# A change to a kernel

A Trainium2 kernel in raw Bass. Each change is traced through the code before it is run; then its result is given, and at the end why.

## The inputs

From the reference program:

~~~python
D_MODEL = 2048
BATCH = 1
SEQ = 256
DEPTH = 1
DEC_BATCH = 8
DEC_SEQ = 4
PAST_LEN = 256
PAGE_SIZE = 128
MIX_WIDTH = D_MODEL
A_WIDTH = MIX_WIDTH // 2
HEAD_DIM = 128
A_HEADS = A_WIDTH // HEAD_DIM
A_KV_HEADS = 2
IDX_HEADS = 16
IDX_DIM = 64
TOPK_MAX = 256
ATT_BLOCK = 128
NUM_BUCKETS = 32
MAX_DISTANCE = 128
B_WIDTH = MIX_WIDTH // 4
B_HEADS = 4
B_DV = B_WIDTH // B_HEADS
B_DK = B_DV // 2
GATE_RANK = 16
GATE_TEMP = 16.0
GLA_CHUNK = 64
C_WIDTH = MIX_WIDTH - A_WIDTH - B_WIDTH
C_GROUPS = 4
C_GROUP_DIM = C_WIDTH // C_GROUPS
GMLP_CHUNK = 128
FF_DIM = ((8 * D_MODEL // 3 + 255) // 256) * 256
PLE_DIM = 256
EPS = 1e-6
PROJ_SIZES = (A_HEADS * HEAD_DIM, A_KV_HEADS * HEAD_DIM, A_KV_HEADS * HEAD_DIM,
              IDX_HEADS * IDX_DIM, IDX_DIM, IDX_HEADS,
              B_HEADS * B_DK, B_HEADS * B_DK, B_WIDTH, GATE_RANK, B_WIDTH,
              C_WIDTH, C_WIDTH)
PROJ_TOTAL = sum(PROJ_SIZES)
kernel_name = "hybrid_dsa_gla_gmlp_decode_step"
~~~

The reference program's inputs, by name, type and shape:

~~~text
x_prompt: float32 [1, 256, 2048]
x_sample: float32 [8, 4, 2048]
cache_k: float32 [1, 20, 128, 2, 128]
cache_v: float32 [1, 20, 128, 2, 128]
cache_idx_k: float32 [1, 20, 128, 64]
state_gla: float32 [1, 8, 4, 64, 128]
page_table: int32 [8, 2]
p_prompt: float32 [1, 1, 256, 256]
p_sample: float32 [1, 8, 4, 256]
g_mix: float32 [1, 2048]
w_in: float32 [1, 2048, 5216]
q_norm_g: float32 [1, 128]
k_norm_g: float32 [1, 128]
rel_bias: float32 [32, 8]
w_gate_b: float32 [1, 16, 256]
b_gate_b: float32 [1, 256]
g_out_b: float32 [1, 128]
g_v_c: float32 [1, 512]
w_spatial: float32 [1, 4, 128, 128]
b_spatial: float32 [1, 4, 128]
w_out: float32 [1, 2048, 2048]
g_ffn: float32 [1, 2048]
w_ffn_gate: float32 [1, 2048, 5632]
w_ffn_up: float32 [1, 2048, 5632]
w_ffn_down: float32 [1, 5632, 2048]
g_ple: float32 [1, 2048]
w_ple_gate: float32 [1, 2048, 2048]
w_ple_proj: float32 [1, 256, 2048]
~~~

## The kernel

This version passes the check below. Parts that the changes do not touch are left out, as marked.

~~~python
from contextlib import ExitStack, contextmanager
import numpy as np
import concourse.bass as bass
from concourse import mybir
F32 = mybir.dt.float32
F32R = mybir.dt.float32r
I32 = mybir.dt.int32
U32 = mybir.dt.uint32
ALU = mybir.AluOpType
ACT = mybir.ActivationFunctionType
AX = mybir.AxisListType
P = 128
D = 2048
KT = D // P
SEQ, NB, NS = 256, 8, 4
TS = NB * NS
T = SEQ + TS
HD, NH, NG = 128, 8, 2
# ... lines 19 to 23 left out
BH, BDK, BDV, RANK = 4, 64, 128, 16
FF, PLE = 5632, 256
EPS = 1e-6
GATE_TEMP = 16.0
NBUCKET, MAXDIST = 32, 128
ROW_Q, ROW_RB, ROW_UC, ROW_K, ROW_V, ROW_KI, ROW_KD, ROW_QI = 0, 8, 12, 16, 18, 20, 21, 22
ROW_QB, ROW_KB, ROW_VB, ROW_VC = 30, 32, 34, 38
# ... lines 31 to 37 left out
N_OUT = D // P
# ... lines 39 to 42 left out
NSLOT = 4
GK = KT + PLE // P
NEG, MARK, TOP, BIG = -3.0e38, float(np.float32(-3.39e38)), 3.0e38, 1.0e30
DMAX = PAST + NS - 1
NDIST = 388
# ... lines 48 to 103 left out
    71: [("vn_nat", 0)],
    72: [("spatial", 0)],
    73: [("past", 0)],
    74: [("gate_rows", 0), ("outputs", 0)],
    76: [("out_norm", 0), ("gelu_u", 0)],
    77: [("state_s", 0)],
    78: [("gelu_u", 1)],
    79: [("state_s", 1), ("first_rows", 0)],
    80: [("gelu_u", 2)],
# ... lines 113 to 119 stand in the diff
        out[name] = (rows, at, cols)
        at += cols
    return out, at
def constants():
    where, total = const_columns()
    c = np.zeros((P, total), np.float32)
    def put(name, a):
        rows, at, cols = where[name]
        c[:rows, at:at + cols] = np.asarray(a, np.float32).reshape(rows, cols)
    p = np.arange(P)
    put("ident", np.eye(P))
    s, t = p[:, None], p[None, :]
    put("lev", np.stack([(s // (2 * L) == t // (2 * L)) & (s % (2 * L) < L) & (t % (2 * L) >= L)
                         for L in LEVELS], 1))
    put("tril", s <= t)
    b, i = np.arange(TS) // NS, np.arange(TS) % NS
    same = b[:, None] == b[None, :]
    put("wsm", (s // NS == t // NS) & (s <= t))
    scan = np.ones((P, T))
    scan[:, 0] = 0
    scan[:, SEQ::NS] = 0
    put("scan", scan)
    z, e, j, tq = p // 64, p % 64 // 32, p % 32 // NS, p % NS
    put("e16", p[:, None] == (2 * j + e)[None, :])
    put("wbm", ((b[None, None, :] == 2 * np.arange(NB // 2)[None, :, None] + z[:, None, None])
                & (i[None, None, :] == tq[:, None, None])) * (ID ** -0.5 * IH ** -0.5))
    adm = same & (i[None, :] <= i[:, None])
    put("adm", np.tile(adm, (4, 1)))
    put("admneg", np.tile(np.where(adm, 0.0, NEG), (4, 1)))
    rb, rt, rh = np.arange(P) // 32, np.arange(P) % 32 // NH, np.arange(P) % NH
    pb, pi, own = p % TS // NS, p % NS, p // TS == p % TS // (2 * NS)
    put("ex", np.stack([own[:, None] & (pb[:, None] == (4 * x + rb)[None, :]) & (pi[:, None] == rt[None, :])
                        for x in range(2)], 1) * BIG)
    put("eb", (p[:, None] < 2 * TS) & (p[:, None] % TS == (rt * NH + rh)[None, :]))
    put("blk", (p % TS // NS)[:, None] == np.arange(NB)[None, :])
    dist = np.maximum(DMAX - np.arange(NDIST), 0)
    half = NBUCKET // 2
# ... lines 157 to 163 stand in the diff
        self.eng, self.sem, self.n = eng, sem, 0
    def __call__(self, ins):
        self.n += 1
        ins.then_inc(self.sem, 1)
        self.eng.wait_ge(self.sem, self.n)
    @contextmanager
    def each(self, i, count, per):
        base, k = self.n, [0]
        def link(ins):
            k[0] += 1
            ins.then_inc(self.sem, 1)
            self.eng.wait_ge(self.sem, i * per + (base + k[0]))
        yield link
        assert k[0] == per, (k[0], per)
        self.n = base + per * count
def build_layer(nc, a, o):
    es = ExitStack()
    with es:
        def sb(name, shape, dt=F32, ctx=es):
            return ctx.enter_context(nc.sbuf_tensor(name, shape, dt))
        sems = {}
        def S(name):
            if name not in sems:
                sems[name] = es.enter_context(nc.semaphore(name))
            return sems[name]
        RW = 9 * P
        raw = sb("w_raw", [P, NSLOT, RW])
        whi = sb("w_hi", [P, NSLOT, RW], F32R)
        wlo = sb("w_lo", [P, NSLOT, RW], F32R)
# ... lines 193 to 195 left out
        gains = sb("gains", [P, 3, KT])
# ... lines 197 to 199 left out
        sq_hi = sb("sq_hi", [P, 2 * T], F32R, ctx=sq_ctx)
        sq_lo = sb("sq_lo", [P, 2 * T], F32R, ctx=sq_ctx)
# ... lines 202 to 205 left out
        tmp1, tmp2, tmp3 = tmp[:, 0, :], tmp[:, 1, :], tmp[:, 2, :]
        epsc = sb("epsc", [P, 1])
        epsw = sb("epsw", [P, 1])
        x_hi = sb("x_hi", [P, KT, T], F32R)
        x_lo = sb("x_lo", [P, KT, T], F32R)
# ... lines 211 to 214 left out
        proj = sb("proj", [P, N_ROWS, T], ctx=proj_ctx)
        def beneath(name, shape):
            with ExitStack() as own:
                return sb(name, shape, F32R, ctx=own)
        choice_r = beneath("choice_r", [P, 3 * P])
        where, n_const = const_columns()
        consts = sb("consts", [P, n_const], ctx=proj_ctx)
        C = {n: consts[0:r, at:at + cols] for n, (r, at, cols) in where.items()}
        bias_p = sb("bias_p", [P, NH, SEQ], ctx=proj_ctx)
        bias_r = beneath("bias_r", [P, T])
        bias_s = sb("bias_s", [P, T], ctx=proj_ctx)
        bias_n = sb("bias_n", [2 * TS, NS], ctx=proj_ctx)
        vnat = sb("vnat", [P, 3, NG * HD], ctx=proj_ctx)
        wi_n = sb("wi_n", [P, 2, IH], ctx=proj_ctx)
        sc = sb("sc", [P, 2, SEQ], ctx=proj_ctx)
        top8 = sb("top8", [P, 8], ctx=proj_ctx)
        chosen_s = beneath("chosen_s", [P, T])
        sc_s = sb("sc_s", [P, T + 7], ctx=proj_ctx)
        top8s = sb("top8s", [P, 8], ctx=proj_ctx)
        sm = sb("sm", [P, 20], ctx=proj_ctx)
        wgb = sb("wgb", [P, 256], ctx=proj_ctx)
        lg2 = sb("lg2", [P, 4, T], ctx=proj_ctx)
        la, lsp = lg2[:, 0:2, :], lg2[:, 2:4, :]
        bc = sb("bc", [P, 2, T], ctx=proj_ctx)
        dd = sb("dd", [P, 2, 2, T], ctx=proj_ctx)
        ebs = sb("ebs", [P, 2, TS], ctx=proj_ctx)
        qes = sb("qes", [P, 2, NB, 32], ctx=proj_ctx)
        att = sb("att", [P, 2, 4, P], ctx=proj_ctx)
        att_c = sb("att_c", [P, 2, 2, P], ctx=proj_ctx)
        att_s = sb("att_s", [P, BH * TS], ctx=proj_ctx)
        ix_ctx = ExitStack()
        rl = [sb(f"rl{tt}", [P, 4, P * (tt + 1)], ctx=ix_ctx) for tt in range(2)]
        rl_s = sb("rl_s", [P, NB // 2, T], ctx=ix_ctx)
# ... lines 248 to 254 stand in the diff
        soft_s = sb("soft_s", [P, T + 3 * P], ctx=proj_ctx)
        proj_ctx.close()
        x_f = proj[:, 0:KT, :]
        SQ = ROW_QI + 3
        qk = proj[:, ROW_QI:ROW_QI + 8, :].rearrange("p (z n r) t -> p z n r t", z=2, n=2)
        qe, ke = qk[:, 0], qk[:, 1]
        kdm = proj[:, ROW_QI:ROW_QI + 2, :].rearrange("p a t -> p (a t)")[:, 0:NB * BDK]\
            .rearrange("p (b n) -> p b n", b=NB)
        prob, pt = soft[:, 0:NR * SEQ], soft[:, NR * SEQ:2 * NR * SEQ]
# ... lines 264 to 270 left out
        def rows(first, last):
            return proj[:, first:last, :].rearrange("p a t -> p (a t)")
# ... lines 273 to 275 left out
        s0 = [rows(r, r + 4)[:, 0:8 * BDV].rearrange("p (b r v) -> p b r v", b=4, r=2) for r in (ROW_K, ROW_VC)]
# ... lines 277 to 287 left out
        n_hi = sb("n_hi", [P, KT, T], F32R)
        h = sb("h", [P, KT, T])
        n_lo = sb("n_lo", [P, KT, T], F32R)
# ... lines 291 to 294 left out
        out_hi = [m0_hi[:, k, :] if k < M0 else m_hi[:, k, :] for k in range(KT)]
        out_lo = [m0_lo[:, k, :] if k < M0 else m_lo[:, k, :] for k in range(KT)]
        p_hi = m_hi[:, 2:4, :]
        p_lo = m_lo[:, 0:2, :]
        acc = es.enter_context(nc.psum_tensor("acc", [P, 2, 512], F32))
        px = es.enter_context(nc.psum_tensor("px", [P, 6, 512], F32))
        table = nc.dram_tensor("bias_table", [NH, NCOPY, NDIST], F32, kind="Internal").ap()
        halves = (KT // 2, KT // 2)
        phases = [("in", N_IN, halves, a["w_in"], 0), ("out", N_OUT, halves, a["w_out"], 0)]
        for hf in range(HALVES):
            phases += [(f"up{hf}", 2 * FH, halves, a["w_gu"], hf * 2 * FH),
                       (f"down{hf}", N_OUT, (6, 5, 6, 5), a["w_down"], hf * 2 * N_OUT)]
        phases += [("ple", N_OUT, (GK // 2, GK // 2), a["w_ple"], 0)]
        stream, tile0, g0, n_tiles = {}, {}, 0, 0
        for name, n, parts, src, first in phases:
            stream[name] = (g0, n, parts, src, first)
            tile0[name] = n_tiles
            g0 += n * len(parts)
            n_tiles += n
        following = {x[0]: y[0] for x, y in zip(phases, phases[1:])}
        loaded = [S(f"w_loaded{s}") for s in range(NSLOT)]
        def chunk(name, i, c):
            g0, n, parts, src, first = stream[name]
            per, in_row = 2 * len(parts), min(len(parts), 2)
            if isinstance(i, int) and i * per + c >= n * len(parts):
                return chunk(following[name], 0, i * per + c - n * len(parts))
            part = c % len(parts)
            row, k0 = i * (per // in_row) + (first + c // in_row), sum(parts[:part])
            if name == "in":
                row = SOURCE[row]
            return i * per + (g0 + c), (g0 + c) % NSLOT, row, k0, parts[part], i * (per // NSLOT) + (g0 + c) // NSLOT, src
        def exists(name, i, c):
            g0, n, parts, src, first = stream[name]
            return name in following or not isinstance(i, int) or i * 2 * len(parts) + c < n * len(parts)
        def load_chunk(sp, name, i, c):
            G, slot, row, k0, kt, nth, src = chunk(name, i, c)
            at = k0 % (src.shape[2] // P)
            merged = src is a["w_in"] and row == MISC_TILE
            if not isinstance(G, int) or G >= NSLOT:
                sp.wait_ge(S("w_lo_done"), G - (NSLOT - 1))
            if merged:
                dst = raw[:, slot, 0:kt * P].rearrange("p (k n) -> p k n", n=P)
                low, high = [src[r, :, at * P:(at + kt) * P].rearrange("p (k n) -> p k n", n=P) for r in (MISC_TILE, KI_TILE)]
                sp.dma_start(dst[:, :, 0:ID], low[:, :, 0:ID]).then_inc(S(f"misc_loaded{slot}"), 16)
                sp.dma_start(dst[:, :, ID:P], high[:, :, ID:P]).then_inc(loaded[slot], 16)
                return
            sp.dma_start(raw[:, slot, 0:kt * P], src[bass.ds(row, 1), :, at * P:(at + kt) * P].rearrange("o p n -> (o p) n"))\
                .then_inc(loaded[slot], 16)
        def load_phase(sp, name):
            g0, n, parts, src, first = stream[name]
            with sp.Fori(0, n // 2) as i:
                for c in range(2 * len(parts)):
                    load_chunk(sp, name, i, c)
        def split_hi(act, name, i, c):
# ... lines 349 to 352 left out
            if not isinstance(G, int) or G >= NSLOT:
                act.wait_ge(S("w_used"), G - (NSLOT - 1))
# ... lines 355 to 367 left out
        def tile_done(name, i, j):
            g0, n, parts, src, first = stream[name]
            return i * (2 * len(parts)) + (g0 + (j + 1) * len(parts))
        def paced_round(eng, name, split, evict, i):
            n_parts = len(stream[name][2])
            for j in range(2):
                for q in range(n_parts):
                    if q == n_parts - 1:
                        evict(i, j)
                    if exists(name, i, j * n_parts + q + NSLOT):
                        split(eng, name, i, j * n_parts + q + NSLOT)
        def paced(eng, name, split, evict, start=0):
            rounds_ = stream[name][1] // 2
            with eng.Fori(start, rounds_ - 1) as i:
                paced_round(eng, name, split, evict, i)
            paced_round(eng, name, split, evict, rounds_ - 1)
        def row_of(ap, k):
            return ap[k] if isinstance(ap, list) else ap[:, k, :]
        def products(out, slot, k0, kt, m_hi_, m_lo_, first=True, last=True, at=0):
            for k in range(kt):
                w_h = whi[:, slot, (at + k) * P:(at + k + 1) * P]
                w_l = wlo[:, slot, (at + k) * P:(at + k + 1) * P]
                nc.tensor.matmul(out, w_h, row_of(m_hi_, k0 + k), start=first and k == 0, stop=False)
                nc.tensor.matmul(out, w_h, row_of(m_lo_, k0 + k), start=False, stop=False)
                ins = nc.tensor.matmul(out, w_l, row_of(m_hi_, k0 + k), start=False, stop=last and k == kt - 1)
            return ins
# ... lines 394 to 399 left out
        def do(stages, half):
            for stage, arg in TIMETABLE.get(half, ()):
                if stage in stages:
                    stages[stage](arg)
        def norm_sums(n):
            bank = 0 if n < 5 else 2
            return px[:, bank:bank + 2, :].rearrange("p b t -> p (b t)")
        levels = [P] + LEVELS
        def index_bank(tt):
# ... lines 409 to 414 stand in the diff
        def blocks(ap, n):
            L, w = levels[n], (T if levels[n] <= NS // 2 else SEQ)
            v = ap[:, :, 0:w].rearrange("p r (b l) -> p r b l", l=2 * L)
            return v[:, :, :, 0:L], v[:, :, :, L:2 * L], w // (2 * L), L
        @block.sync
        def _(sp):
            for k0, k1, parts in BEGIN:
                sp.dma_start(x_f[:, k0:k1, :], a["xT"][:, k0:k1, :]).then_inc(S(f"x_loaded{k0}"), 16)
                for t, c in parts:
                    sp.dma_start(quarter(raw, t, c), a["w_in"][SOURCE[t], :, 4 * c * P:4 * (c + 1) * P])\
                        .then_inc(loaded[2 * (c // 2) + t] if c % 2 else S(f"w_quarter{t}{c}"), 16)
            sp.dma_start(small[:, 0:9], a["small"]).then_inc(S("small_loaded"), 16)
# ... lines 427 to 433 stand in the diff
                load_chunk(sp, "in", c // NSLOT, c % NSLOT)
                if c == 3 * NSLOT + 1:
                    sp.wait_ge(S("acc_read"), kept(ROW_KI))
                    sp.dma_start(proj[0:ID, ROW_KD, :], proj[ID:P, ROW_KI, :]).then_inc(S("ki_copied"), 16)
            load_phase(sp, "out")
            for hf in range(HALVES):
                load_phase(sp, f"up{hf}")
                if hf == 0:
                    sp.dma_start(p_f[:, :, :], a["pT"]).then_inc(S("p_loaded"), 16)
                load_phase(sp, f"down{hf}")
            load_phase(sp, "ple")
            for m0, m1 in ((0, 8), (8, 12), (12, 14), (14, 15)):
                sp.wait_ge(S("y_ready"), m1)
                sp.dma_start(o["yT"][:, m0:m1, :], h[:, m0:m1, :]).then_inc(S("y_stored"), 16)
            for c, done, n in ((0, S("y_first"), 1), (T // 2, S("y_ready"), N_OUT)):
                sp.wait_ge(done, n)
                sp.dma_start(o["yT"][:, N_OUT - 1, c:c + T // 2], h[:, N_OUT - 1, c:c + T // 2]).then_inc(S("y_stored"), 16)
            sp.wait_ge(S("y_stored"), 16 * 6)
        @block.gpsimd
        def _(pool):
            link = Steps(pool, S("pool_step"))
            nc.gpsimd.memset(epsc[:, :], EPS)
            nc.gpsimd.memset(ones[:, :], 1.0).then_inc(S("ones_ready"), 1)
# ... lines 457 to 462 stand in the diff
            nc.gpsimd.dma_start(pages[:, :], a["pages"]).then_inc(S("pages_loaded"), 16)
            pool.wait_ge(S("pages_loaded"), 16)
            def page(b, n):
                return pool.value_load(pages[0:1, b * NPG + n:b * NPG + n + 1], min_val=0, max_val=NPOOL - 1)
            pool.wait_ge(S("x_ready"), KT)
            pool.wait_ge(S("x_sq"), 2)
            for b in range(NB):
                for n in range(NPG):
                    src = a["cache_ik"][bass.ds(page(b, n), 1), :, :].rearrange("o p n -> (o p) n")
                    pool.dma_start(ki_s[:, b, n * PAGE:(n + 1) * PAGE], src).then_inc(S("ki_pages"), 16)
            def read_bias(dst, first, rows_, keys):
                src = bass.AP(tensor=table.tensor, offset=first, ap=[[NDIST - 1, rows_], [NCOPY * NDIST, NH], [1, keys]])
# ... lines 475 to 497 left out
            pool.wait_ge(S("att_zero"), 1)
# ... lines 499 to 514 left out
            two, low = slice(0, 2 * TS), slice(TS, 2 * TS)
            link(nc.gpsimd.tensor_copy(bias_s[two, PAST:T].rearrange("p (b i) -> p b i", b=NB),
                                       bias_n[:, :].unsqueeze(1).broadcast_to([2 * TS, NB, NS])))
            link(nc.gpsimd.tensor_copy(prob_s[two, :].bitcast(F32R), bias_s[two, :]))
            link(nc.gpsimd.tensor_tensor(bias_r[low, :], bias_s[low, :], prob_s[low, :], ALU.subtract))
            link(nc.gpsimd.tensor_copy(bias_r[0:TS, :], bias_s[0:TS, :]))
# ... lines 521 to 540 left out
            nc.gpsimd.tensor_tensor(ws, ws, C["tril"].unsqueeze(1).broadcast_to([P, 4, P]), ALU.mult)
            nc.gpsimd.tensor_tensor(wss, wss, C["wsm"], ALU.mult)\
# ... lines 543 to 547 left out
            pool.dma_start(s0[0], a["state"][:, 0:4, :, :]).then_inc(S("s0_loaded"), 16)
# ... lines 549 to 552 left out
            pool.dma_start(s0[1], a["state"][:, 4:8, :, :]).then_inc(S("s0_loaded"), 16)
            pool.wait_ge(S("kdn_ready"), 1)
            pool.wait_ge(S("level_s_read"), 1)
            nc.gpsimd.tensor_tensor(kdm, kdn_s.unsqueeze(1).broadcast_to([P, NB, BDK]),
                                    C["blk"].unsqueeze(2).broadcast_to([P, NB, BDK]), ALU.mult).then_inc(S("kdm_ready"), 1)
# ... lines 558 to 560 left out
            pool.dma_start(o["gla_s"][:, 0:4, :, :], s0[0]).then_inc(S("state_stored"), 16)
# ... lines 562 to 567 left out
            pool.dma_start(o["gla_s"][:, 4:8, :, :], s0[1]).then_inc(S("state_stored"), 16)
            for nth, name in enumerate(["out", f"down{HALVES - 1}"]):
                pool.wait_ge(S("ms_mm"), nth + 1)
                link(nc.gpsimd.memset(ssq[:, :], 0.0))
                with pool.Fori(0, KT) as m, link.each(m, KT, 1) as lk:
# ... lines 573 to 576 left out
                    pool.wait_ge(S("ssq_added"), m + (nth * KT + 1))
        @block.scalar
        def _(act):
            link = Steps(act, S("act_step"))
# ... lines 581 to 585 left out
            def keep_raw(t):
                act.wait_ge(S("w_used"), 6 if t == 2 else 3 + t)
# ... lines 588 to 592 left out
            for k0, k1, parts in BEGIN:
# ... lines 594 to 596 left out
                for t, c in parts:
                    act.wait_ge(loaded[2 * (c // 2) + t] if c % 2 else S(f"w_quarter{t}{c}"), 16)
                    done, _ = quarter_hi(t, c)
                    A(quarter(whi, t, c), quarter(raw, t, c), ACT.Copy).then_inc(done, 4 if (t, c) == (1, 3) else 1)
# ... lines 601 to 612 left out
            act.wait_ge(S("consts_loaded"), 32)
# ... lines 614 to 616 left out
            def bias_out(_):
                act.wait_ge(S("btab_ready"), 1)
                act.dma_start(table, btab[:, :].unsqueeze(1).broadcast_to([NH, NCOPY, NDIST])).then_inc(S("table_written"), 16)
            def index(q):
                act.wait_ge(S("idx_mm"), q + 1)
                for tt in range(2):
                    if q:
                        act.wait_ge(S("rl_free"), 2 * q - 1 + tt)
                    bank = index_bank(tt)
# ... lines 626 to 763 left out
            act.wait_ge(S("w_used"), 2 * N_IN)
# ... lines 765 to 780 left out
            for hf in range(HALVES):
                def gate(i, j):
                    if j == 0:
                        act.wait_ge(S("acc_read"), i * 2 + (tile0[f"up{hf}"] + 1))
                        nc.scalar.activation(tmp2, tmp1, ACT.Silu).then_inc(S("gate_ready"), 1)
# ... lines 786 to 790 left out
            nc.scalar.activation(p_hi, p_f[:, :, :], ACT.Copy).then_inc(S("p_hi_ready"), 1)
            def sigmoid(i, j):
                act.wait_ge(S("acc_read"), i * 2 + (tile0["ple"] + j + 1))
                nc.scalar.activation(tmp2, tmp1, ACT.Sigmoid).then_inc(S("ple_gate"), 1)
# ... lines 795 to 797 left out
        def _(dve):
            link = Steps(dve, S("dve_step"))
            V = nc.vector
            for k0, k1, parts in BEGIN:
                for k in range(k0, k1):
                    dve.wait_ge(S("x_hi_ready"), k + 1)
                    V.scalar_tensor_tensor(x_lo[:, k, :], x_f[:, k, :], gains[:, 0, k:k + 1],
                                           x_hi[:, k, :].bitcast(F32), ALU.mult, ALU.subtract).then_inc(S("x_ready"), 1)
                for t, c in parts:
                    dve.wait_ge(*quarter_hi(t, c))
                    done, _ = quarter_lo(t, c)
                    V.tensor_tensor(quarter(wlo, t, c), quarter(raw, t, c), quarter(whi, t, c).bitcast(F32), ALU.subtract)\
                        .then_inc(done, 1)
# ... lines 811 to 815 left out
            def keep(t):
                dve.wait_ge(S("w_used"), 2 * t + 2)
                V.tensor_tensor(proj[:, ORDER[t], :], acc[:, (t + 1) % 2, 0:T], rstd[:, :], ALU.mult).then_inc(S("acc_read"), 1)
# ... lines 819 to 840 left out
            def weights(_):
# ... lines 842 to 844 left out
                V.tensor_tensor(wb[:, :, :], px[:, 3, 64:64 + TS].unsqueeze(1).broadcast_to([P, NB // 2, TS]),
                                C["wbm"].rearrange("p (b t) -> p b t", b=NB // 2), ALU.mult).then_inc(S("weights_done"), 1)
# ... lines 847 to 855 left out
            def bias_table(_):
                dve.wait_ge(S("btab_mm"), 1)
                V.tensor_copy(btab[:, :], px[0:NH, 2, 0:NDIST]).then_inc(S("btab_ready"), 1)
# ... lines 859 to 892 left out
            def pick_s(arg):
                r0, r1 = arg
                if r0 == 0:
                    dve.wait_ge(S("att_zero"), 1)
# ... lines 897 to 943 left out
            def scale_q(_):
                V.tensor_scalar(qb, qb, BDK ** -0.5, None, ALU.mult).then_inc(S("qb_scaled"), 1)
# ... lines 946 to 952 left out
            def level(v):
                dve.wait_ge(S("level_mm"), v + 1)
                if v == 0:
                    dve.wait_ge(S("att_zero"), 1)
                for m in VISITS[v]:
                    bank = level_bank(m)
# ... lines 959 to 961 left out
                    else:
                        mask = C["ident"] if m == 0 else C["lev"][:, (m - 2) * P:(m - 1) * P]
                        V.copy_predicated(att[:, :, :, :], mask.bitcast(U32).unsqueeze(1).unsqueeze(1).broadcast_to([P, 2, 4, P]),
                                          px[:, bank:bank + 2, :].rearrange("p e (a t) -> p e a t", a=4)).then_inc(S("level_read"), 1)
                        dve.wait_ge(S("level_read"), m + 1)
                for m in (() if v == 4 else (2 * v, 2 * v + 1)):
# ... lines 968 to 971 left out
                    V.tensor_tensor(blocks(ke[:, m % 2], m)[0], k1, e1, ALU.mult).then_inc(S("level_ready"), 1)
# ... lines 973 to 989 left out
            def decayed(_):
                dve.wait_ge(S("e_last"), 1)
                link(V.memset(qes[:, :, :, :], 0.0))
                for e in range(2):
                    pp = slice(64 * e, 64 * e + 64)
                    V.tensor_tensor(qes[pp, :, :, NS * e:NS * e + NS], by_seq(proj[pp, ROW_QB:ROW_QB + 2, SEQ:T]), by_seq(ebs[pp, :, :]),
                                    ALU.mult)
                V.tensor_tensor(kdT, kb, dd[:, 1, :, :], ALU.mult).then_inc(S("kd_ready"), 1)
# ... lines 998 to 1009 left out
            def softmax_s(x):
# ... lines 1011 to 1014 left out
                V.tensor_scalar(prob_s, prob_s, sm[:, 18:19], None, ALU.mult).then_inc(S("p_s_ready"), 1)
# ... lines 1016 to 1039 left out
            def state_s(half):
                dve.wait_ge(S("ss_mm"), half + 1)
                dve.wait_ge(S("s0_decayed"), 1)
                bank = 0 if half else 4
                new = px[:, bank:bank + 2, :].rearrange("p r (b v) -> p b r v", b=4)
                V.tensor_tensor(s0[half], s0[half], new, ALU.add)\
# ... lines 1046 to 1056 left out
            def gelu_u(r):
                dve.wait_ge(S("gelu_ready"), r + 1)
                V.tensor_tensor(proj[:, ROW_UC + r, :], gsum[:, r, :], proj[:, ROW_UC + r, :], ALU.mult)\
# ... lines 1060 to 1065 left out
            for half in range(FIRST_STAGE, 2 * N_IN):
# ... lines 1067 to 1069 left out
                if half < 2 * N_IN - 1:
                    split_lo(dve, "in", 0, half + NSLOT)
            for c in range(1, len(M_PARTS)):
                cs = slice(*M_PARTS[c])
# ... lines 1074 to 1076 left out
                if c == 1:
                    split_lo(dve, "in", 0, 2 * N_IN - 1 + NSLOT)
# ... lines 1079 to 1081 left out
            def tile_into_h(m, bank, chunks, tile, gain, lk):
                dve.wait_ge(S("w_used"), chunks)
                hm = one(h, m)
                V.tensor_tensor(hm, hm, acc[:, bank, 0:T], ALU.add).then_inc(S("acc_read"), 1)
# ... lines 1086 to 1088 left out
                lk(V.tensor_scalar(tmp1, hm, gains[:, gain, bass.ds(m, 1)], None, ALU.mult))
# ... lines 1090 to 1092 left out
            def rounds(name, evict_tile, per):
                n_rounds = stream[name][1] // 2
                with dve.Fori(0, n_rounds - 1) as i, link.each(i, n_rounds - 1, per) as lk:
                    paced_round(dve, name, split_lo, lambda i, j: evict_tile(i, j, lk), i)
                paced_round(dve, name, split_lo, lambda i, j: evict_tile(i, j, link), n_rounds - 1)
            t0 = tile0["out"]
            def into_h(i, j, lk):
                dve.wait_ge(S("h_loaded"), 32)
                dve.wait_ge(S("state_stored"), 16 * 3)
                tile_into_h(i * 2 + j, j, tile_done("out", i, j), i * 2 + (t0 + j + 1), 1, lk)
            rounds("out", into_h, 4)
            for hf in range(HALVES):
                ut = tile0[f"up{hf}"]
                def hidden(i, j, lk):
                    dve.wait_ge(S("w_used"), tile_done(f"up{hf}", i, j))
                    dve.wait_ge(S("root_ready"), 2)
                    if j == 0:
                        V.tensor_tensor(tmp1, acc[:, 0, 0:T], rstd[:, :], ALU.mult).then_inc(S("acc_read"), 1)
                        return
                    V.tensor_tensor(tmp3, acc[:, 1, 0:T], rstd[:, :], ALU.mult).then_inc(S("acc_read"), 1)
                    dve.wait_ge(S("acc_read"), i * 2 + (ut + 2))
                    dve.wait_ge(S("gate_ready"), i + (hf * FH + 1))
                    lk(V.tensor_tensor(tmp3, tmp3, tmp2, ALU.mult))
                    lk(V.tensor_copy(one(a_hi, i), tmp3))
                    V.tensor_tensor(one(a_lo, i), tmp3, one(a_hi, i).bitcast(F32), ALU.subtract)\
                        .then_inc(S("a_ready"), 1)
                    dve.wait_ge(S("a_ready"), i + (hf * FH + 1))
                rounds(f"up{hf}", hidden, 2)
                dt, gain, name = tile0[f"down{hf}"], 2 if hf == HALVES - 1 else None, f"down{hf}"
                def more_h(i, j, lk):
                    tile_into_h(i * 2 + j, j, tile_done(name, i, j), i * 2 + (dt + j + 1), gain, lk)
                rounds(name, more_h, 0 if gain is None else 4)
            dve.wait_ge(S("p_hi_ready"), 1)
            V.tensor_tensor(p_lo, p_f[:, :, :], p_hi.bitcast(F32), ALU.subtract).then_inc(S("p_ready2"), 1)
            def ple(i, j, lk):
                dve.wait_ge(S("gate_mm"), i * 2 + (j + 1))
# ... lines 1129 to 1142 stand in the diff
            rounds("ple", ple, 2)
        @block.tensor
        def _(pe):
            M = nc.tensor.matmul
            tr = nc.tensor.transpose
            ident = C["ident"]
            def group(name, i, j, out, hi_, lo_, ready=lambda k: None, after=lambda q: None, between=None):
                n_parts = len(stream[name][2])
                for q in range(n_parts):
# ... lines 1152 to 1154 left out
                    at = 0
                    if between and q == 0:
                        at = kt // 2
                        products(out, slot, k0, at, hi_, lo_, last=False)
                        between()
                    products(out, slot, k0 + at, kt - at, hi_, lo_, first=q == 0 and not at, last=q == n_parts - 1, at=at)\
                        .then_inc(S("w_used"), 1)
                    after(q)
            def tile_free(name, i, per, j):
                if isinstance(i, int) and tile0[name] + per * i + j < 2:
                    return
                pe.wait_ge(S("acc_read"), i * per + (tile0[name] + j - 1))
            def mean_squares(n):
                M(px[:, 5, 0:T], ones[:, :], ssq[:, :], start=True, stop=True).then_inc(S("ms_mm"), 1)
            firsts = [(0, 0, 0, 2), (0, 0, 2, 4), (1, 0, 0, 4)] + [(t, c, 4 * c, 4 * c + 4) for c in range(1, 4) for t in range(2)]
            for t, c, k0, k1 in firsts:
                out, w_h, w_l = px[:, t, 0:T], quarter(whi, t, c), quarter(wlo, t, c)
                pe.wait_ge(*quarter_hi(t, c))
                for k in range(k0, k1):
                    pe.wait_ge(S("x_hi_ready"), k + 1)
                    M(out, w_h[:, k % 4 * P:k % 4 * P + P], x_hi[:, k, :], start=k == 0, stop=False)
                for k in range(k0, k1):
                    pe.wait_ge(S("x_ready"), k + 1)
                    M(out, w_h[:, k % 4 * P:k % 4 * P + P], x_lo[:, k, :], start=False, stop=False)
                pe.wait_ge(*quarter_lo(t, c))
                for k in range(k0, k1):
                    ins = M(out, w_l[:, k % 4 * P:k % 4 * P + P], x_hi[:, k, :], start=False, stop=k == KT - 1)
                if c % 2:
                    ins.then_inc(S("w_used"), 1)
# ... lines 1184 to 1189 left out
            def weights(_):
                pe.wait_ge(S("acc_read"), kept(ROW_KI))
                pe.wait_ge(S("consts_loaded"), 32)
                for tt in range(2):
                    M(px[:, 3, IH * tt:IH * tt + IH], proj[:, ROW_KI, P * tt:P * tt + P], ident[:, 0:IH], start=True, stop=True)
                M(px[:, 3, 64:64 + TS], C["e16"], proj[:, ROW_KI, SEQ:T], start=True, stop=True)\
                    .then_inc(S("weights_mm"), 1)
            def bias_table(_):
                M(px[0:NH, 2, 0:NDIST], relb[:, :], C["bucket"], start=True, stop=True).then_inc(S("btab_mm"), 1)
            def index(q):
# ... lines 1200 to 1203 left out
                for tt in range(2):
                    nk, bank = P * (tt + 1), index_bank(tt)
                    for jj in range(2):
                        for e in range(2):
                            pp = slice(64 * e, 64 * e + 64)
                            ins = M(px[:, bank + e, 256 * jj:256 * jj + nk],
                                    proj[pp, ROW_QI + 2 * q + jj, P * tt:P * tt + P], proj[pp, ROW_KI if e else ROW_KD, 0:nk],
                                    start=True, stop=True)
                ins.then_inc(S("idx_mm"), 1)
            def index_end(_):
                pe.wait_ge(S("relu_s_done"), 1)
                pe.wait_ge(S("btab_ready"), 1)
                for pair in range(NB // 2):
                    ins = M(px[TS * pair:TS * pair + TS, 2, 0:T], wb[:, pair, :], rl_s[:, pair, :], start=True, stop=True)
                ins.then_inc(S("idx_s_acc"), 1)
            def index_s(_):
# ... lines 1220 to 1222 left out
                for b in range(NB):
                    for e in range(2):
                        at = 64 * (b % 2) + 32 * e
                        ins = M(px[at:at + 32, 2 + b // 2, 0:T], qi_s[64 * e:64 * e + 64, b, :], ki_s[64 * e:64 * e + 64, b, :],
                                start=True, stop=True)
                ins.then_inc(S("idx_s_mm"), 1)
            def norm(n):
# ... lines 1230 to 1236 left out
                for c0, c1 in ((0, 512), (512, 2 * T)):
                    M(sums[:, c0:c1], ones_r[:, :], sq_hi[:, c0:c1], start=True, stop=False)
                    ins = M(sums[:, c0:c1], ones_r[:, :], sq_lo[:, c0:c1], start=False, stop=True)
# ... lines 1240 to 1248 left out
            def softmax(u):
# ... lines 1250 to 1256 left out
                for r0 in range(0, NR, per):
                    bank = px[:, 2 + r0 * nk // 512, :]
                    for r in range(per):
                        ins = M(bank[:, r * nk:(r + 1) * nk], proj[:, NR * g + r0 + r, P * tt:P * tt + P],
# ... lines 1261 to 1272 left out
            def mix(u):
                tt, g = UNITS[u]
                pe.wait_ge(S("pt_ready"), u + 1)
                for s in range(tt + 1):
                    ins = M(px[:, 2, :], vnat[:, s, g * HD:(g + 1) * HD], pt[:, NR * P * s:NR * P * (s + 1)],
                            start=s == 0, stop=s == tt)
                ins.then_inc(S("mix_mm"), 1)
            def gate(_):
                pe.wait_ge(S("wgb_loaded"), 16)
                pe.wait_ge(S("norm_root"), 1)
                for r in range(2):
                    ins = M(px[:, r, 0:T], wgb[:, r * P:(r + 1) * P], proj[:, ROW_KI, :], start=True, stop=True)
# ... lines 1285 to 1289 left out
            def level(v):
# ... lines 1291 to 1293 left out
                if v == 1:
                    pe.wait_ge(S("pt_ready"), 4)
                    pe.wait_ge(S("pt_s_ready"), 2)
                if v == 3:
                    pe.wait_ge(S("vbn_ready"), 1)
                if v == 0:
                    pe.wait_ge(S("mix_s_out"), 1)
                    pe.wait_ge(S("exp_s_ready"), 2)
                    pe.wait_ge(S("qb_scaled"), 1)
                    pe.wait_ge(S("acc_read"), kept(ROW_KB + 1))
# ... lines 1304 to 1315 stand in the diff
                for n, m in enumerate((0, 7, 8)):
                    q_, k_ = pairs(m)
                    for r in range(2):
                        for e in range(2):
                            pp, at = slice(64 * e, 64 * e + 64), TS * (2 * r + e)
                            ins = M(px[at:at + TS, e, TS * n:TS * n + TS], k_[pp, r, SEQ:T], q_[pp, r, SEQ:T],
                                    start=True, stop=True)
                ins.then_inc(S("level_s_mm"), 1)
            def vn_nat(_):
# ... lines 1325 to 1329 left out
                for g in range(4):
                    ins = M(px[TS * g:TS * g + TS, 4, 0:P], proj[:, ROW_VC + g, SEQ:T], ident, start=True, stop=True)
                ins.then_inc(S("vn_mm"), 1)
            def vb_nat(_):
# ... lines 1334 to 1340 left out
                for q in range(BH):
                    ins = M(px[TS * q:TS * q + TS, 4, 0:BDV], proj[:, ROW_VB + q, SEQ:T], ident, start=True, stop=True)
                ins.then_inc(S("vb_mm"), 1)
            def softmax_s(x):
# ... lines 1345 to 1352 left out
                M(out, ex_r[:, P * x:P * x + P], chosen_s[:, :], start=True, stop=False)
                M(out, eb_r, bias_r[:, :], start=False, stop=False)
                for b4 in range(4):
                    for g in range(NG):
                        ins = M(out[32 * b4:32 * b4 + 32, :], qpad[:, 4 * x + b4, g, :], k_s[x][:, b4, g, :],
# ... lines 1358 to 1365 left out
            def mix_s(x):
                pe.wait_ge(S("pt_s_ready"), x + 1)
                pe.wait_ge(S("v_pages"), 16 * 4 * NPG * (x + 1))
                for s, w in enumerate(widths):
                    for b4 in range(4):
                        at = P * s + 32 * b4
                        ins = M(px[32 * b4:32 * b4 + 32, 3 * x, 0:NG * HD], pt_s[:, at:at + 32],
# ... lines 1373 to 1379 left out
            def kd_nat(_):
# ... lines 1381 to 1385 left out
                for hd in range(BH):
                    own = ident[:, BDK * (hd % 2):BDK * (hd % 2) + BDK]
                    ins = M(px[TS * hd:TS * hd + TS, 0, 0:BDK], kdT[:, hd // 2, SEQ:T], own, start=True, stop=True)
                ins.then_inc(S("kd_mm"), 1)
            def outputs(_):
                pe.wait_ge(S("gsum_ready"), 1)
                pe.wait_ge(S("past_ready"), 1)
                for r in range(2):
                    for e in range(2):
                        hd = 2 * r + e
                        vs = slice(BDV * hd, BDV * hd + BDV)
                        M(px[:, hd, 0:P], vbn[:, 0, vs], att[:, e, r, :], start=True, stop=True)
                        M(px[:, hd, P:SEQ], vbn[:, 0, vs], att_c[:, e, r, :], start=True, stop=False)
                        M(px[:, hd, P:SEQ], vbn[:, 1, vs], att[:, e, 2 + r, :], start=False, stop=True)
# ... lines 1400 to 1426 left out
            def out_norm(_):
                pe.wait_ge(S("osq_ready"), 1)
                for q in range(BH):
                    ins = M(px[:, q, 0:T], ones[:, :], osq[:, q, :], start=True, stop=True)
                ins.then_inc(S("o_ssq"), 1)
            def state_s(half):
                pe.wait_ge(S("kdm_ready"), 1)
                pe.wait_ge(S("o_root") if half else S("state_p_ready"), 1)
                bank = 0 if half else 4
                for b in range(4):
                    for r in range(2):
                        for e in range(2):
                            own = slice(TS * (2 * r + e), TS * (2 * r + e) + TS)
                            ins = M(px[64 * e:64 * e + 64, bank + r, BDV * b:BDV * b + BDV], kdm[own, 4 * half + b, :], vbn_s[own, :],
                                    start=True, stop=True)
                ins.then_inc(S("ss_mm"), 1)
            def spatial(_):
# ... lines 1444 to 1447 left out
                for g in range(4):
                    cs = slice(P * g, P * g + P)
                    for tt in range(2):
                        M(px[:, g, P * tt:P * tt + P], vnn[:, tt, cs], ws[:, g, :], start=True, stop=True)
                M(px[:, 5, 0:4 * TS], vnn_s, wss, start=True, stop=True).then_inc(S("sp_gm"), 1)
# ... lines 1453 to 1457 left out
            for t in range(NSLOT, N_IN):
                if t == NSLOT:
# ... lines 1460 to 1462 left out
                group("in", t // 2, t % 2, acc[:, (t + 1) % 2, 0:T], x_hi, x_lo, after=lambda q: do(stages, 2 * t + q),
                      between=squares_sum if t == NSLOT else None)
            for c, (a0, a1) in enumerate(M_PARTS):
                pe.wait_ge(S("m_ready"), c + 1)
                for j in range(2):
# ... lines 1468 to 1470 left out
                    ins = products(acc[:, j, 0:T], (2 * N_IN + 2 * j + a0 // 8) % NSLOT, a0, a1 - a0, out_hi, out_lo, first=c == 0, last=a1 == KT,
                                   at=a0 % 8)
                    if (a1, j) in ((8, 0), (16, 1)):
                        ins.then_inc(S("w_used"), 1)
                    if (a1, j) == (16, 0):
                        ins.then_inc(S("w_used"), 2)
            with pe.Fori(1, N_OUT // 2) as i:
# ... lines 1478 to 1480 left out
            def behind_norm(name, n, hi_, lo_):
                g0, _, parts, *_ = stream[name]
                tile_free(name, 0, 2, 0)
                pe.wait_ge(S("w_lo_done"), g0 + 1)
                pe.wait_ge(S("n_ready"), n * KT - 1)
                products(acc[:, 0, 0:T], g0 % NSLOT, 0, parts[0], hi_, lo_, last=False).then_inc(S("w_used"), 1)
                pe.wait_ge(S("w_lo_done"), g0 + 2)
                rest = KT - parts[0]
                products(acc[:, 0, 0:T], (g0 + 1) % NSLOT, parts[0], rest - 1, hi_, lo_, first=False, last=False)
                pe.wait_ge(S("n_ready"), n * KT)
                ins = products(acc[:, 0, 0:T], (g0 + 1) % NSLOT, KT - 1, 1, hi_, lo_, first=False, at=rest - 1)
                ins.then_inc(S("w_used") if name != "ple" else S("gate_mm"), 1)
                pe.wait_ge(S("ssq_added"), n * KT)
                mean_squares(n)
            for hf in range(HALVES):
# ... lines 1496 to 1499 left out
                with pe.Fori(1 if hf == 0 else 0, FH) as i:
                    for j in range(2):
                        tile_free(f"up{hf}", i, 2, j)
                        group(f"up{hf}", i, j, acc[:, j, 0:T], n_hi, n_lo)
                def hidden_ready(k):
                    pe.wait_ge(S("a_ready"), FH * hf + k)
                for j in range(2):
                    tile_free(f"down{hf}", 0, 2, j)
                    group(f"down{hf}", 0, j, acc[:, j, 0:T], a_hi, a_lo, ready=hidden_ready)
                with pe.Fori(1, N_OUT // 2) as i:
                    for j in range(2):
# ... lines 1511 to 1535 stand in the diff
    k, m = w.shape
    return np.ascontiguousarray(w.reshape(kt, P, m // P, P).transpose(2, 1, 0, 3).reshape(m // P, P, kt * P))
def kernel(**inputs):
    import concourse.bacc as bacc
    from concourse.bass_utils import run_bass_kernel_spmd
    x = {k: np.asarray(v) for k, v in inputs.items()}
    def featT(p, s, n):
        both = np.concatenate([p.reshape(SEQ, n * P), s.reshape(TS, n * P)])
        return np.ascontiguousarray(both.T.reshape(n, P, T).transpose(1, 0, 2))
    w = x["w_in"][0]
    edges = np.cumsum([0, NH * HD, NG * HD, NG * HD, IH * ID, ID, IH, BH * BDK, BH * BDK, BH * BDV, RANK,
                       BH * BDV, 4 * P, 4 * P])
    q, k, v, qi, ki, wi, qb, kb, vb, gb, rb, uc, vc = [w[:, s:e] for s, e in zip(edges, edges[1:])]
    misc = np.zeros((D, P), w.dtype)
    misc[:, 0:IH] = wi
    misc[:, GB0:GB0 + RANK] = gb
    w_in = np.concatenate([qi, ki, ki, misc, q, k, v, qb, kb, vb, vc, rb, uc], axis=1)
    gate, up = tiles(x["w_ffn_gate"][0], KT), tiles(x["w_ffn_up"][0], KT)
    down = x["w_ffn_down"][0].reshape(HALVES, 2, DK, P, N_OUT, P).transpose(0, 4, 1, 3, 2, 5)
    small = np.concatenate([x["q_norm_g"][0][:, None], x["k_norm_g"][0][:, None], x["g_out_b"][0][:, None],
                            x["b_gate_b"][0].reshape(2, P).T, x["g_v_c"][0].reshape(4, P).T], axis=1)
    w_sp = x["w_spatial"][0].transpose(2, 0, 1)
    arrays = {
        "xT": featT(x["x_prompt"], x["x_sample"], KT),
        "pT": featT(x["p_prompt"], x["p_sample"], PLE // P),
        "gains": np.stack([x[g][0].reshape(KT, P).T for g in ("g_mix", "g_ffn", "g_ple")], axis=1),
        "small": small,
        "pages": x["page_table"].reshape(1, NB * NPG).astype(np.int32),
        "w_in": tiles(w_in, KT),
        "w_out": tiles(x["w_out"][0], KT),
        "w_gu": np.stack([gate, up], axis=1).reshape(2 * FT, P, KT * P),
        "w_down": down.reshape(HALVES * N_OUT * 2, P, DK * P),
        "w_ple": np.concatenate([tiles(x["w_ple_gate"][0], KT), tiles(x["w_ple_proj"][0], PLE // P)], axis=2),
        "cache_k": x["cache_k"][0].transpose(0, 3, 2, 1),
        "cache_v": x["cache_v"][0].reshape(NPOOL, PAGE, NG * HD),
        "cache_ik": np.tile(x["cache_idx_k"][0].transpose(0, 2, 1), (1, 2, 1)),
        "state": x["state_gla"][0].reshape(NB, 2, 2, BDK, BDV).transpose(2, 3, 0, 1, 4).reshape(P, NB, 2, BDV),
        "rel_bias": x["rel_bias"],
        "w_gate_b": x["w_gate_b"][0],
        "w_sp": w_sp,
        "w_sps": np.tile(w_sp[0:NS, :, 0:NS], (NB, 1, NB)),
# ... lines 1577 to 1579 left out
    arrays = {k_: np.ascontiguousarray(v_) for k_, v_ in arrays.items()}
# ... lines 1581 to 1586 left out
    y, kv, kiT, gp, gs, vn = [np.asarray(r.results[0][f"out_{n}"]) for n in SHAPES]
# ... lines 1588 to 1598 left out
~~~

## The check

Each version is built for the chip and then run in the instruction-level simulator with its race detector on. The run must end, and the outputs must be finite and agree with the reference within bounds. A version can fail by a data race, a semaphore race, a deadlock, NaN or inf, wrong values, a read of memory that it has not written, or a refusal by the build. The simulator fills memory that was never written with NaN and refuses most reads of bytes that still belong to an earlier tile.

## Change 1, to the kernel above

~~~diff
--- before.py
+++ after.py
@@ -113,7 +113,7 @@
 }
 CONST = {"ex": (P, 2 * P), "eb": (P, P), "ident": (P, P), "lev": (P, 7 * P), "tril": (P, P), "wsm": (P, P),
          "scan": (P, T), "e16": (P, P), "wbm": (P, NB // 2 * TS), "adm": (P, TS), "admneg": (P, TS),
-         "blk": (P, NB), "bucket": (NBUCKET, NDIST)}
+         "blk": (P, NB), "bucket": (P, NDIST)}
 def const_columns():
     at, out = 0, {}
     for name, (rows, cols) in CONST.items():
@@ -157,7 +157,7 @@
     large = half + (np.log(np.maximum(dist, 1).astype(np.float32) / half)
                     / np.float32(np.log(MAXDIST / half)) * (NBUCKET - half)).astype(np.int32)
     bucket = np.where(dist < half, dist, np.minimum(large, NBUCKET - 1))
-    put("bucket", np.arange(NBUCKET)[:, None] == bucket[None, :])
+    put("bucket", p[:, None] == bucket[None, :])
     return c
 class Steps:
     def __init__(self, eng, sem):
@@ -248,7 +248,7 @@
         wb = sb("wb", [P, NB // 2, TS], ctx=ix_ctx)
         qi_s = sb("qi_s", [P, NB, 32], ctx=ix_ctx)
         btab = sb("btab", [NH, NDIST], ctx=ix_ctx)
-        relb = sb("relb", [NBUCKET, NH], ctx=ix_ctx)
+        relb = sb("relb", [P, NH], ctx=ix_ctx)
         ix_ctx.close()
         soft = sb("soft", [P, 2 * NR * SEQ + NB * NG * 32], ctx=proj_ctx)
         sp_o = sb("sp_o", [P, 2, BDV], ctx=proj_ctx)
@@ -409,6 +409,7 @@
             return 0 if tt else 4
         def level_bank(m):
             return 4 if m and m % 2 == 0 else 0
+        PARTS = {1: [(0, P, 0)], 2: [(0, 64, 64)], 3: [(0, 64, 0), (64, P, 64)]}
         VISITS = [(0,), (1, 2), (3, 4), (5, 6), (7, 8)]
         def by_seq(ap):
             return ap.rearrange("p r (b i) -> p r b i", i=NS)
@@ -427,7 +428,8 @@
             for c in range(NSLOT):
                 load_chunk(sp, "in", 1, c)
             sp.dma_start(consts[:, :], a["consts"]).then_inc(S("consts_loaded"), 16)
-            sp.dma_start(relb[:, :], a["rel_bias"]).then_inc(S("consts_loaded"), 16)
+            sp.wait_ge(S("att_zero"), 1)
+            sp.dma_start(relb[0:NBUCKET, :], a["rel_bias"]).then_inc(S("consts_loaded"), 16)
             sp.wait_ge(S("att_zero"), 1)
             sp.dma_start(wgb[GB0:GB0 + RANK, :], a["w_gate_b"]).then_inc(S("wgb_loaded"), 16)
             for c in range(2 * NSLOT, 2 * N_IN):
@@ -457,6 +459,7 @@
             nc.gpsimd.memset(att[:, :, :, :], 0.0)
             nc.gpsimd.memset(att_s[:, :], 0.0)
             nc.gpsimd.memset(wgb[:, :], 0.0)
+            nc.gpsimd.memset(relb[:, :], 0.0)
             nc.gpsimd.memset(vnat[:, 2, :], 0.0)
             nc.gpsimd.memset(bias_s[:, :], 0.0)
             nc.gpsimd.memset(sc_s[:, T:T + 7], TOP).then_inc(S("att_zero"), 1)
@@ -1129,14 +1132,15 @@
                 dve.wait_ge(S("root_ready"), 3)
                 V.tensor_tensor(tmp1, acc[:, j, 0:T], rstd[:, :], ALU.mult).then_inc(S("acc_read"), 1)
                 dve.wait_ge(S("ple_gate"), i * 2 + (j + 1))
-                dve.wait_ge(S("w_used"), tile_done("ple", i, j))
                 hm = one(h, i * 2 + j)
                 if isinstance(i, int) and (i, j) == (N_OUT // 2 - 1, 1):
                     half = T // 2
-                    for c, done in ((0, S("y_first")), (half, S("y_ready"))):
-                        link(V.tensor_tensor(tmp3[:, c:c + half], tmp2[:, c:c + half], px[:, j, c:c + half], ALU.mult))
+                    for c, done, mm, count in ((0, S("y_first"), S("first_mm"), 1), (half, S("y_ready"), S("w_used"), tile_done("ple", i, j))):
+                        dve.wait_ge(mm, count)
+                        link(V.tensor_tensor(tmp3[:, c:c + half], tmp2[:, c:c + half], px[:, 2 if c else 1, c:c + half], ALU.mult))
                         V.tensor_tensor(hm[:, c:c + half], hm[:, c:c + half], tmp3[:, c:c + half], ALU.add).then_inc(done, 1)
                     return
+                dve.wait_ge(S("w_used"), tile_done("ple", i, j))
                 lk(V.tensor_tensor(tmp3, tmp2, px[:, j, 0:T], ALU.mult))
                 V.tensor_tensor(hm, hm, tmp3, ALU.add).then_inc(S("y_ready"), 1)
                 dve.wait_ge(S("y_ready"), i * 2 + (j + 1))
@@ -1304,12 +1308,13 @@
                 for m in VISITS[v]:
                     (q_, k_), bank = pairs(m), level_bank(m)
                     for tt in range(1 if m == 1 else 2):
-                        tq = 1 if m == 1 else tt
                         for r in range(2):
-                            for e in range(2):
-                                pp = slice(64 * e, 64 * e + 64)
-                                ins = M(px[:, bank + e, 256 * tt + P * r:256 * tt + P * r + P], k_[pp, r, P * tt:P * tt + P],
-                                        q_[pp, r, P * tq:P * tq + P], start=True, stop=True)
+                            for s0, s1, t0 in PARTS[min(m, 3) if m else 3]:
+                                for e in range(2):
+                                    pp, first, tq = slice(64 * e, 64 * e + 64), P * tt, P * (1 if m == 1 else tt)
+                                    at = 256 * tt + P * r + t0
+                                    ins = M(px[s0:s1, bank + e, at:at + s1 - s0], k_[pp, r, first + s0:first + s1],
+                                            q_[pp, r, tq + t0:tq + t0 + s1 - s0], start=True, stop=True)
                 ins.then_inc(S("level_mm"), 1)
             def level_s(_):
                 pe.wait_ge(S("level_read"), 9)
@@ -1511,25 +1516,34 @@
                         tile_free(f"down{hf}", i, 2, j)
                         group(f"down{hf}", i, j, acc[:, j, 0:T], a_hi, a_lo)
             g0, _, parts, *_ = stream["ple"]
-            def ple(i, j):
+            def ple(i, j, at_end=False):
                 tile_free("ple", i, 2, j)
                 pe.wait_ge(S("w_lo_done"), i * 4 + (g0 + 2 * j + 1))
                 products(acc[:, j, 0:T], (g0 + 2 * j) % NSLOT, 0, parts[0], n_hi, n_lo, last=False).then_inc(S("w_used"), 1)
                 pe.wait_ge(S("w_lo_done"), i * 4 + (g0 + 2 * j + 2))
                 products(acc[:, j, 0:T], (g0 + 2 * j + 1) % NSLOT, parts[0], KT - parts[0], n_hi, n_lo, first=False)\
                     .then_inc(S("gate_mm"), 1)
-                if not isinstance(i, int):
+                if not isinstance(i, int) or i:
                     pe.wait_ge(S("y_ready"), i * 2 + (j - 1))
-                inputs(j)
+                if at_end:
+                    last_inputs()
+                else:
+                    inputs(j)
             def inputs(j):
                 products(px[:, j, 0:T], (g0 + 2 * j + 1) % NSLOT, 0, GK - KT, p_hi, p_lo, at=KT - parts[0]).then_inc(S("w_used"), 1)
+            def last_inputs():
+                for bank, c0, c1, done in ((1, 0, T // 2, S("first_mm")), (2, T // 2, T, S("w_used"))):
+                    products(px[:, bank, c0:c1], (g0 + 3) % NSLOT, 0, GK - KT, p_hi[:, :, c0:c1], p_lo[:, :, c0:c1], at=KT - parts[0])\
+                        .then_inc(done, 1)
             behind_norm("ple", 2, n_hi, n_lo)
             pe.wait_ge(S("p_ready2"), 1)
             inputs(0)
             ple(0, 1)
-            with pe.Fori(1, N_OUT // 2) as i:
+            with pe.Fori(1, N_OUT // 2 - 1) as i:
                 for j in range(2):
                     ple(i, j)
+            for j in range(2):
+                ple(N_OUT // 2 - 1, j, at_end=j == 1)
 SHAPES = {"yT": (P, KT, T), "kvT": (P, 4, T), "kiT": (ID, T), "gla_p": (P, 2, BDV), "gla_s": (P, NB, 2, BDV),
           "vn_s": (P, 4, TS)}
 def tiles(w, kt):
~~~

### Trace

1. Hunks in order.
   - `CONST["bucket"]` and `put("bucket", ...)`: 32 rows become 128.
   - `relb`: `[32, NH]` becomes `[P, NH]`.
   - `PARTS` added beside `VISITS`.
   - Sync: `wait_ge(att_zero, 1)` before the `relb` load, which now fills rows 0:32.
   - GpSimd: `memset(relb, 0)` ahead of the `att_zero` increment.
   - DVE `ple`: the `w_used` wait is moved, and the last tile reads px banks 1 and 2 under `first_mm` and `w_used`.
   - PE `level`: products cut to 64-wide pieces, px banks 0/1 and 4/5.
   - PE `ple`: round 7 peeled, `last_inputs` added, `y_ready` waits for integer i.

2. Bucket constant. `p = np.arange(P)` is still that array at the last `put`; `s`, `t`, `z`, `e`, `j` and others are bound, but not `p`. `p[:, None] == bucket[None, :]` has shape 128 x 388, equal to the reshape target. Bucket values are at most 31, so rows 32..127 are 0. The column count stays 388, so `n_const` does not move.

3. `relb`. The matmul `M(px[0:NH, 2, 0:NDIST], relb[:, :], C["bucket"])` now contracts 128 rows. Who writes rows 32..127 of `relb`? The memset does, with 0. Zero times zero adds nothing, so the table keeps its values. A [P, 8] fp32 tensor takes 32 bytes a partition, and shorter tensors already reserve those bytes on all partitions, so no address moves.

4. Order of memset and DMA. The memset is followed by two more memsets and by `memset(sc_s...).then_inc(att_zero)`. Per the Trainium skill's GPSIMD page, an instruction completes when all eight cores are done, and each core takes its queue in order. `att_zero >= 1` therefore covers `relb`. Could the earlier Sync wait deadlock? The visible Pool instructions ahead of `att_zero` are memsets with no wait, and Sync had the same wait one line later. `consts_loaded` still reaches 32 only when both loads are in, and the visible readers wait for 32. Are the bytes of `relb` held by something live at the start? Its place is in `ix_ctx`, above `proj` and `consts`; the buffers sharing it (`soft` and later) are written after the index stage.

5. `level` coverage. Masks: m=0 identity, m=1 whole cross tile, m>=2 `lev` number m-2 with L = 64, 32, ..., 1.
   - m=1: `PARTS[1]` = (0,128,0), tt=0 only, tq=128, at = P*r: identical to the old product.
   - m=2, L=64: the mask needs s<64, t>=64. `PARTS[2]` = (0,64,64) writes partitions 0:64, columns 256tt+128r+64 to +128, with rhs columns 64:128. Covered.
   - m=3, L=32: pairs lie inside a 64-block. (0,64,0) and (64,128,64) cover both. The same holds for m=8 and for the diagonal at m=0.

6. Legality of the pieces. lhsT is 64 partitions x 64 columns, rhs 64 x 64, output at partition 0 or 64, both valid column positions. Is one bank written from two row tiles at once? e=0 uses SBUF rows 0:64 and bank+0; e=1 uses rows 64:128 and bank+1. The loop order r, piece, e never sends two row tiles to one bank. Two pieces of one e are different column tiles of the same row tile. Each product has start and stop both True, so clearing bits harms no open sum. The local `s0` shadows the state list only inside this function, whose printed body does not use the list.

7. Reading what was not written. `copy_predicated(att, mask, px[:, bank:bank+2, :])` covers all 512 columns of two banks on 128 partitions, while at m=2 the PE fills only a part. Has every element been written earlier?
   - Banks 0/1: `index` with tt=1 has `index_bank` 0 and nk=256, so 256*jj + 256 fills columns 0:512 of both banks on all partitions. m=0 is safe.
   - Banks 4/5: `index` tt=0 fills 0:128 and 256:384; `index_s` fills 0:288. Columns 384:512 remain. The transposes of the prompt softmax are in left-out lines. Their result `pt` is 1024 wide, two banks, with scores in banks 2 and 3 and the mix in bank 2; and `level(1)`, the first visit using bank 4, waits `pt_ready` 4. That wait points to banks 4/5 as the transposes' home, filled fully by tt=1 units. It is not printed outright, so a small risk stays.
   
   The PSUM page says a start clears bits, not data, so old bytes remain readable; they are finite and the mask drops them.

8. `level` semaphores. `ins.then_inc(level_mm)` stays on the last matmul, and PE matmuls complete in order. Waits ahead of the products are unchanged.

9. PE `ple` rounds. `Fori(1, 7)` runs rounds 1..6, then round 7 is peeled. `tile_free("ple", 7, 2, j)` waits `acc_read` 14+tile0+j-1, the loop's formula. `w_lo_done` is 28+g0+2j+1, then +2. `y_ready` is 13 for j=0 (tile 12 has left bank 0) and 14 for j=1 (tile 13 has left bank 1). For i=0, `or i` is false, and bank 1 has no earlier tile of this phase. DVE reaches 14 after tile 13, which needs nothing from tile 15: no cycle.

10. `last_inputs`. Half 0:144 goes to bank 1 and half 144:288 to bank 2, each within one bank. `p_hi[:, :, c0:c1]` is three-dimensional, so `row_of` works; k runs over 2 rows. Weight slot (g0+3)%4 equals (g0+2j+1)%4 for j=1. `w_used` gets one increment, as `inputs` gave, so the total is g0+32 = `tile_done("ple", 7, 1)` = 28+g0+4. Bank 2's earlier readers belong to the input phase, finished before the out projection.

11. DVE last tile. `rounds` peels i=7 as an integer, so (7,1) matches. First half: `first_mm` >= 1, read bank 1 columns 0:144. Second: `w_used` >= g0+32, read bank 2 columns 144:288. The PE may be writing bank 2 during the first read, but it is another bank. The c values 0 and 144 select banks 1 and 2, agreeing with the PE. `link` orders tmp3 before each add; `y_first` 1 and `y_ready` 16 match the Sync waits. Other tiles wait `w_used` after the `hm` view is formed, before any px read. `first_mm` is one more semaphore; the total cannot be formed from the printed lines.

12. Weighing. No fault follows from the printed code. The riskiest access is the whole-bank `copy_predicated` over partly refreshed banks 4/5; `index` closes banks 0/1, and `pe.wait_ge(S("pt_ready"), 4)` points to full earlier writes of 4/5. The split last tile is closed by the bank choice and the `y_ready` 14 wait. The forecast is that the version passes.

Verdict before the run: it passes the check (chance of passing: 87 in 100).

### Result

The version passed the check. It also gave the right result on a Trainium2 chip.

## Why change 1 passed

A near version failed with a data race:

~~~text
PsumBankConflict: PSUM bank conflict (core 0): DVE READ(px) and the earlier PE WRITE(px) both use PSUM bank 3, partitions 0-31, and nothing orders them: the earlier instruction is PE instruction #10392 and engine DVE is only synchronized with PE instructions through #10386.
Prior Instruction I-8102 :  PE Matmult out=[dt.float32@px_set+656:[[3072, 128], [1, 144]]] in=[dt.float32r@x_hi_set+1008:[[4608, 128], [1, 144]], dt.float32r@w_lo_set+2176:[[4608, 128], [1, 128]]] start_tensor_calc=False stop_tensor_calc=True tile_size=(128, 128) tile_position=(0, 0)  update:S[w_used]++1
[cut]
~~~

From that version to this one:

~~~diff
--- before.py
+++ after.py
@@ -1138,5 +1138,5 @@
                     for c, done, mm, count in ((0, S("y_first"), S("first_mm"), 1), (half, S("y_ready"), S("w_used"), tile_done("ple", i, j))):
                         dve.wait_ge(mm, count)
-                        link(V.tensor_tensor(tmp3[:, c:c + half], tmp2[:, c:c + half], px[:, j, c:c + half], ALU.mult))
+                        link(V.tensor_tensor(tmp3[:, c:c + half], tmp2[:, c:c + half], px[:, 2 if c else 1, c:c + half], ALU.mult))
                         V.tensor_tensor(hm[:, c:c + half], hm[:, c:c + half], tmp3[:, c:c + half], ALU.add).then_inc(done, 1)
                     return
@@ -1533,6 +1533,6 @@
                 products(px[:, j, 0:T], (g0 + 2 * j + 1) % NSLOT, 0, GK - KT, p_hi, p_lo, at=KT - parts[0]).then_inc(S("w_used"), 1)
             def last_inputs():
-                for c0, c1, done in ((0, T // 2, S("first_mm")), (T // 2, T, S("w_used"))):
-                    products(px[:, 1, c0:c1], (g0 + 3) % NSLOT, 0, GK - KT, p_hi[:, :, c0:c1], p_lo[:, :, c0:c1], at=KT - parts[0])\
+                for bank, c0, c1, done in ((1, 0, T // 2, S("first_mm")), (2, T // 2, T, S("w_used"))):
+                    products(px[:, bank, c0:c1], (g0 + 3) % NSLOT, 0, GK - KT, p_hi[:, :, c0:c1], p_lo[:, :, c0:c1], at=KT - parts[0])\
                         .then_inc(done, 1)
             behind_norm("ple", 2, n_hi, n_lo)
~~~

The likeliest place to break is the last `ple` tile, where DVE now reads the first half while the PE still computes the second. `first_mm` covers the six matmuls of columns 0:144, not the six of the second half. What keeps it right is that `last_inputs` writes the halves to px banks 1 and 2, and DVE picks the same ones with `px[:, 2 if c else 1, c:c + half]`.

The near version kept both halves in `px[:, 1, ...]`. Its message names the pair. The PE write at px+656 is 512+144, so it is the second half in px bank 1; the message's bank 3 follows if `acc` holds the first two. DVE was ordered only through #10386, and the write is #10392, exactly six matmuls (2 k-rows times 3) later. Disjoint columns do not help. The PSUM page's rule is that engines must be kept apart by bank and 32-partition quadrant, and the message applies it by bank and partitions.

In the second half, `w_used` at `tile_done("ple", i, j)` orders the read. `y_ready` at 14 orders the reuse of px bank 1 after tile 13.

The trace in hindsight. The forecast was right. Step 11 decided it, noting that the PE may write bank 2 during the first read, "but it is another bank"; steps 9 and 10 supplied the waits and the unchanged `w_used` total. Step 7 rested on left-out lines: it inferred from `pt_ready` 4 that columns 384:512 of px banks 4 and 5 had been written. The pass settles that no unwritten read occurs there, but not which instruction fills them. Step 10's claim that earlier readers of px bank 2 belong to the input phase also leans partly on left-out code; the run showed no conflict. Step 11's uncounted semaphore total is settled by the build.

To carry over. When a product is split so that another engine can read the first part before the rest is done, check that the parts lie in different PSUM banks (or quadrants), not merely in different columns, and that reader and writer choose the same bank for each part.
